# Expert dispatch of the MoE layer: smaller per-round slot count, with a second round for the overflow

A Trainium2 kernel in raw Bass, reviewed for correctness before it was run.

## The reference

~~~python
import math
import jax
import jax.numpy as jnp
from jax import lax
import numpy as np
D_MODEL = 1024
BATCH = 1
SEQ = 256
DEPTH = 2
HEAD_DIM = 64
N_MIXERS = 4
GROUP_HEADS = D_MODEL // HEAD_DIM // N_MIXERS
GROUP_WIDTH = GROUP_HEADS * HEAD_DIM
MIX_WIDTH = N_MIXERS * GROUP_WIDTH
MLA_Q_RANK = 256
MLA_KV_RANK = 128
MLA_NOPE = 64
MLA_ROPE = 32
MLA_V = HEAD_DIM
DIL_CONFIGS = ((128, 1), (512, 4), (2048, 16))
DIFF_QK = HEAD_DIM // 2
DIFF_V = HEAD_DIM
D_FF_DENSE = 2816
N_EXPERTS = 8
TOP_K = 2
D_FF_EXPERT = 3584
N_DENSE = (DEPTH + 1) // 2
N_MOE = DEPTH // 2
ROPE_THETA = 10000.0
NORM_EPS = 1e-6
BLOCK = 128
NEG_INF = -1e30
IN_SIZES = (MLA_Q_RANK, MLA_KV_RANK, MLA_ROPE,
            GROUP_WIDTH, GROUP_WIDTH, GROUP_WIDTH,
            GROUP_WIDTH, GROUP_WIDTH, GROUP_WIDTH, GROUP_HEADS,
            GROUP_WIDTH, GROUP_WIDTH, GROUP_WIDTH)
IN_WIDTH = 2724
kernel_name = 'hybrid_parallel_group_decoder'
def _rmsnorm(x, g):
    xf = x.astype(jnp.float32)
    y = xf * lax.rsqrt(jnp.mean(xf * xf, axis=-1, keepdims=True) + NORM_EPS)
    return (y * g.astype(jnp.float32)).astype(x.dtype)
def _rope(x, pos):
    half = x.shape[-1] // 2
    inv = ROPE_THETA ** (-jnp.arange(half, dtype=jnp.float32) / half)
    ang = pos.astype(jnp.float32)[:, None] * inv[None, :]
    cos = jnp.cos(ang)[None, :, None, :]
    sin = jnp.sin(ang)[None, :, None, :]
    xf = x.astype(jnp.float32)
    x1, x2 = xf[..., :half], xf[..., half:]
    return jnp.concatenate([x1 * cos - x2 * sin, x2 * cos + x1 * sin], axis=-1).astype(x.dtype)
def _q_block(t, i):
    return lax.dynamic_slice_in_dim(t, i * BLOCK, BLOCK, axis=1)
def _causal_mask(i, s_len):
    q_pos = i * BLOCK + jnp.arange(BLOCK)
    return jnp.arange(s_len)[None, :] <= q_pos[:, None]
def _masked_softmax(s, mask):
    return jax.nn.softmax(jnp.where(mask, s, NEG_INF), axis=-1)
def _causal_sweep(block_fn, s_len):
    out = lax.map(block_fn, jnp.arange(s_len // BLOCK))
    nblk, b, blk, h, dv = out.shape
    return out.transpose(1, 0, 2, 3, 4).reshape(b, nblk * blk, h, dv)
def _mla(cq, ckv, kr, g_ql, g_kvl, w_uq, w_ukv, pos):
    b, s_len, _ = cq.shape
    q = (_rmsnorm(cq, g_ql) @ w_uq).reshape(b, s_len, GROUP_HEADS, MLA_NOPE + MLA_ROPE)
    q_nope, q_rot = q[..., :MLA_NOPE], _rope(q[..., MLA_NOPE:], pos)
    kv = (_rmsnorm(ckv, g_kvl) @ w_ukv).reshape(b, s_len, GROUP_HEADS, MLA_NOPE + MLA_V)
    k_nope, v = kv[..., :MLA_NOPE], kv[..., MLA_NOPE:]
    k_rot = _rope(kr[:, :, None, :], pos)[:, :, 0]
    scale = (MLA_NOPE + MLA_ROPE) ** -0.5
    def block_fn(i):
        s = (jnp.einsum('bqhd,bkhd->bhqk', _q_block(q_nope, i), k_nope)
             + jnp.einsum('bqhd,bkd->bhqk', _q_block(q_rot, i), k_rot)).astype(jnp.float32) * scale
        p = _masked_softmax(s, _causal_mask(i, s_len))
        return jnp.einsum('bhqk,bkhd->bqhd', p.astype(v.dtype), v)
    return _causal_sweep(block_fn, s_len)
def _dilated_branch(q, k, v, window, dilation):
    b, s_len, h, dh = q.shape
    n = window // dilation
    span = n * dilation
    s_pad = -(-s_len // span) * span
    nb = s_pad // span
    def to_sub(t):
        t = jnp.pad(t, ((0, 0), (0, s_pad - s_len), (0, 0), (0, 0)))
        t = t.reshape(b, s_pad // dilation, dilation, h, dh).transpose(0, 2, 3, 1, 4)
        return t.reshape(b, dilation, h, nb, n, dh)
    def with_prev(t):
        prev = jnp.concatenate([jnp.zeros_like(t[:, :, :, :1]), t[:, :, :, :-1]], axis=3)
        return jnp.concatenate([prev, t], axis=4)
    qs = to_sub(q)
    kk, vv = with_prev(to_sub(k)), with_prev(to_sub(v))
    s = jnp.einsum('brhnid,brhnjd->brhnij', qs, kk).astype(jnp.float32) * dh ** -0.5
    i_idx = jnp.arange(n)[:, None]
    c_idx = jnp.arange(2 * n)[None, :]
    band = (c_idx >= i_idx) & (c_idx <= i_idx + n)
    valid = band[None] & ((jnp.arange(nb) > 0)[:, None, None] | (c_idx >= n)[None])
    s = jnp.where(valid, s, NEG_INF)
    m = jnp.max(s, axis=-1, keepdims=True)
    p = jnp.exp(s - m)
    l = jnp.sum(p, axis=-1, keepdims=True)
    o = jnp.einsum('brhnij,brhnjd->brhnid', p.astype(v.dtype), vv).astype(jnp.float32) / l
    lse = (m + jnp.log(l))[..., 0]
    o = o.reshape(b, dilation, h, s_pad // dilation, dh).transpose(0, 3, 1, 2, 4).reshape(b, s_pad, h, dh)[:, :s_len]
    lse = lse.reshape(b, dilation, h, s_pad // dilation).transpose(0, 3, 1, 2).reshape(b, s_pad, h)[:, :s_len]
    return o, lse
def _dilated_attention(q, k, v):
    outs, lses = [], []
    for window, dilation in DIL_CONFIGS:
        o, lse = _dilated_branch(q, k, v, window, dilation)
        outs.append(o)
        lses.append(lse)
    w = jax.nn.softmax(jnp.stack(lses, axis=0), axis=0)
    return jnp.sum(w[..., None] * jnp.stack(outs, axis=0), axis=0)
def _forgetting_attention(q, k, v, f_logit):
    s_len = q.shape[1]
    log_f = jax.nn.log_sigmoid(f_logit.astype(jnp.float32))
    c = jnp.cumsum(log_f, axis=1).transpose(0, 2, 1)
    scale = HEAD_DIM ** -0.5
    def block_fn(i):
        c_q = lax.dynamic_slice_in_dim(c, i * BLOCK, BLOCK, axis=2)
        s = jnp.einsum('bqhd,bkhd->bhqk', _q_block(q, i), k).astype(jnp.float32) * scale
        s = s + c_q[..., :, None] - c[..., None, :]
        p = _masked_softmax(s, _causal_mask(i, s_len))
        return jnp.einsum('bhqk,bkhd->bqhd', p.astype(v.dtype), v)
    return _causal_sweep(block_fn, s_len)
def _differential_attention(q, k, v, lam, g_sub, lam_init, pos):
    b, s_len, _ = q.shape
    q = _rope(q.reshape(b, s_len, 2 * GROUP_HEADS, DIFF_QK), pos).reshape(b, s_len, GROUP_HEADS, 2, DIFF_QK)
    k = _rope(k.reshape(b, s_len, 2 * GROUP_HEADS, DIFF_QK), pos).reshape(b, s_len, GROUP_HEADS, 2, DIFF_QK)
    v = v.reshape(b, s_len, GROUP_HEADS, DIFF_V)
    q1, q2 = q[..., 0, :], q[..., 1, :]
    k1, k2 = k[..., 0, :], k[..., 1, :]
    scale = DIFF_QK ** -0.5
    def block_fn(i):
        mask = _causal_mask(i, s_len)
        s1 = jnp.einsum('bqhd,bkhd->bhqk', _q_block(q1, i), k1).astype(jnp.float32) * scale
        s2 = jnp.einsum('bqhd,bkhd->bhqk', _q_block(q2, i), k2).astype(jnp.float32) * scale
        p = _masked_softmax(s1, mask) - lam * _masked_softmax(s2, mask)
        return jnp.einsum('bhqk,bkhd->bqhd', p.astype(v.dtype), v)
    o = _causal_sweep(block_fn, s_len)
    return _rmsnorm(o, g_sub) * (1.0 - lam_init)
def _swiglu(h, w_gate, w_up, w_down):
    return (jax.nn.silu(h @ w_gate) * (h @ w_up)) @ w_down
def _moe(h, w_router, w_gate, w_up, w_down):
    b, s_len, d = h.shape
    t = h.reshape(b * s_len, d)
    logits = (t @ w_router).astype(jnp.float32)
    top_val, top_idx = lax.top_k(logits, TOP_K)
    weights = jax.nn.softmax(top_val, axis=-1)
    gates = jnp.sum(jax.nn.one_hot(top_idx, N_EXPERTS, dtype=jnp.float32) * weights[..., None], axis=1)
    y = jnp.zeros((b * s_len, d), jnp.float32)
    for e in range(N_EXPERTS):
        y = y + gates[:, e:e + 1] * _swiglu(t, w_gate[e], w_up[e], w_down[e]).astype(jnp.float32)
    return y.reshape(b, s_len, d).astype(h.dtype)
def _normal(key, shape, scale):
    return jax.random.normal(key, shape, jnp.float32) * scale
def setup_inputs(seed: int = 0) -> dict:
    key = jax.random.key(seed)
    ks = jax.random.split(key, 24)
    gain = lambda k, shape: 1.0 + _normal(k, shape, 0.01)
    return {
        'x': _normal(ks[0], (BATCH, SEQ, D_MODEL), 1.0),
        'g_mix': gain(ks[1], (DEPTH, D_MODEL)),
        'w_in': _normal(ks[2], (DEPTH, D_MODEL, IN_WIDTH), D_MODEL ** -0.5),
        'b_forget': _normal(ks[3], (DEPTH, GROUP_HEADS), 0.1),
        'g_q_lat': gain(ks[4], (DEPTH, MLA_Q_RANK)),
        'g_kv_lat': gain(ks[5], (DEPTH, MLA_KV_RANK)),
        'w_uq': _normal(ks[6], (DEPTH, MLA_Q_RANK, GROUP_HEADS * (MLA_NOPE + MLA_ROPE)), MLA_Q_RANK ** -0.5),
        'w_ukv': _normal(ks[7], (DEPTH, MLA_KV_RANK, GROUP_HEADS * (MLA_NOPE + MLA_V)), MLA_KV_RANK ** -0.5),
        'lambda_q1': _normal(ks[8], (DEPTH, DIFF_QK), 0.1),
        'lambda_k1': _normal(ks[9], (DEPTH, DIFF_QK), 0.1),
        'lambda_q2': _normal(ks[10], (DEPTH, DIFF_QK), 0.1),
        'lambda_k2': _normal(ks[11], (DEPTH, DIFF_QK), 0.1),
        'g_diff_sub': gain(ks[12], (DEPTH, DIFF_V)),
        'w_out': _normal(ks[13], (DEPTH, MIX_WIDTH, D_MODEL), MIX_WIDTH ** -0.5),
        'g_ffn': gain(ks[14], (DEPTH, D_MODEL)),
        'w_ffn_gate': _normal(ks[15], (N_DENSE, D_MODEL, D_FF_DENSE), D_MODEL ** -0.5),
        'w_ffn_up': _normal(ks[16], (N_DENSE, D_MODEL, D_FF_DENSE), D_MODEL ** -0.5),
        'w_ffn_down': _normal(ks[17], (N_DENSE, D_FF_DENSE, D_MODEL), D_FF_DENSE ** -0.5),
        'w_router': _normal(ks[18], (N_MOE, D_MODEL, N_EXPERTS), D_MODEL ** -0.5),
        'w_exp_gate': _normal(ks[19], (N_MOE, N_EXPERTS, D_MODEL, D_FF_EXPERT), D_MODEL ** -0.5),
        'w_exp_up': _normal(ks[20], (N_MOE, N_EXPERTS, D_MODEL, D_FF_EXPERT), D_MODEL ** -0.5),
        'w_exp_down': _normal(ks[21], (N_MOE, N_EXPERTS, D_FF_EXPERT, D_MODEL), D_FF_EXPERT ** -0.5),
        'g_final': gain(ks[22], (D_MODEL,)),
    }
def reference(x, g_mix, w_in, b_forget, g_q_lat, g_kv_lat, w_uq, w_ukv,
              lambda_q1, lambda_k1, lambda_q2, lambda_k2, g_diff_sub, w_out,
              g_ffn, w_ffn_gate, w_ffn_up, w_ffn_down,
              w_router, w_exp_gate, w_exp_up, w_exp_down, g_final):
    b, s_len, _ = x.shape
    pos = jnp.arange(s_len)
    offsets = []
    acc = 0
    for size in IN_SIZES[:-1]:
        acc += size
        offsets.append(acc)
    for l in range(DEPTH):
        h = _rmsnorm(x, g_mix[l])
        z = h @ w_in[l]
        (cq, ckv, kr, q_b, k_b, v_b, q_c, k_c, v_c, f_c, q_d, k_d, v_d) = jnp.split(z, offsets, axis=-1)
        heads = lambda t: t.reshape(b, s_len, GROUP_HEADS, HEAD_DIM)
        y_a = _mla(cq, ckv, kr, g_q_lat[l], g_kv_lat[l], w_uq[l], w_ukv[l], pos)
        y_b = _dilated_attention(_rope(heads(q_b), pos), _rope(heads(k_b), pos), heads(v_b))
        y_c = _forgetting_attention(heads(q_c), heads(k_c), heads(v_c), f_c + b_forget[l])
        lam_init = 0.8 - 0.6 * math.exp(-0.3 * l)
        lam = (jnp.exp(jnp.sum(lambda_q1[l] * lambda_k1[l]).astype(jnp.float32))
               - jnp.exp(jnp.sum(lambda_q2[l] * lambda_k2[l]).astype(jnp.float32)) + lam_init)
        y_d = _differential_attention(q_d, k_d, v_d, lam, g_diff_sub[l], lam_init, pos)
        y = jnp.concatenate([t.reshape(b, s_len, GROUP_WIDTH).astype(x.dtype) for t in (y_a, y_b, y_c, y_d)], axis=-1)
        x = x + y @ w_out[l]
        h = _rmsnorm(x, g_ffn[l])
        if l % 2 == 0:
            x = x + _swiglu(h, w_ffn_gate[l // 2], w_ffn_up[l // 2], w_ffn_down[l // 2])
        else:
            x = x + _moe(h, w_router[l // 2], w_exp_gate[l // 2], w_exp_up[l // 2], w_exp_down[l // 2])
    return _rmsnorm(x, g_final)
_drawn_inputs = setup_inputs
def setup_inputs(seed=0):
    import zlib
    import numpy as np
    out = dict(_drawn_inputs(seed))
    spreads = {}
    factors = {'g_mix': 3.965,
     'g_q_lat': 8.0,
     'g_kv_lat': 8.0,
     'g_diff_sub': 16.034,
     'g_final': 31.929,
     'g_ffn': 5.279}
    for name, (base, spread) in spreads.items():
        noise = np.random.default_rng([zlib.crc32(name.encode()), seed]).standard_normal(out[name].shape)
        drawn = base * np.exp(spread * noise) if base else spread * noise
        out[name] = jnp.asarray(drawn.astype(out[name].dtype))
    for name, factor in factors.items():
        out[name] = (out[name] * factor).astype(out[name].dtype)
    return out
~~~

## The kernel before

This version passed the check below.

Parts that the change does not touch are left out, as marked.

~~~python
import math
from contextlib import ExitStack
import concourse.bass as bass
import numpy as np
from concourse import mybir
F32 = mybir.dt.float32
F32R = mybir.dt.float32r
I32 = mybir.dt.int32
U32 = mybir.dt.uint32
ALU = mybir.AluOpType
ACT = mybir.ActivationFunctionType
AX = mybir.AxisListType
P = 128
D_MODEL, SEQ, DEPTH = 1024, 256, 2
TILES = SEQ // P
KC = D_MODEL // P
HEADS, HEAD_DIM = 4, 64
GROUP = HEADS * HEAD_DIM
Q_RANK, KV_RANK, NOPE, ROT = 256, 128, 64, 32
QK_A = NOPE + ROT
DIFF_QK = 32
IN_WIDTH = 2724
D_FF, D_FF_EXPERT, EXPERTS = 2816, 3584, 8
EPS = 1e-6
NEG = -1e30
DIL_CONFIGS = ((128, 1), (512, 4), (2048, 16))
AUG = HEAD_DIM + 2
CQ, CKV, KR = 0, 256, 384
QB, KB_, VB = 416, 672, 928
QCOL, KCOL, VCOL, FCOL = 1184, 1440, 1696, 1952
QD, KD, VD = 1956, 2212, 2468
Z_COLS = ((0, 416), (QD, VD), (VD, IN_WIDTH), (QB, VB), (VB, KCOL), (KCOL, FCOL))
NZ = len(Z_COLS)
RING = 7
SLOT = 4096
FW = 512
FF_STEPS = -(-D_FF // FW)
EX_STEPS = D_FF_EXPERT // FW
EX_CHUNKS = 3 * EX_STEPS
assert EX_CHUNKS % RING == 0
SLOTS = 128
ROUNDS = -(-SEQ // SLOTS)
ITEMS = EXPERTS * ROUNDS
JOBS = (("D", 0, 8, 0, 128), ("D", 1, 4, 0, 256), ("D", 1, 4, 4, 256), ("A", 0, 4, 0, 128),
        ("A", 1, 4, 0, 256), ("B", 0, 4, 0, 128), ("B", 1, 4, 0, 256), ("C", 0, 4, 0, 128),
        ("C", 1, 4, 0, 256))
NJ = len(JOBS)
SCALE = {"A": QK_A ** -0.5, "B": HEAD_DIM ** -0.5, "C": 1.0, "D": DIFF_QK ** -0.5}
YCOL = {"A": 0, "B": GROUP, "C": 2 * GROUP, "D": 3 * GROUP}
D_JOBS = 3
MIXER = ["Z00", "Z01", "Z10", "Z11", "LT", "Z20", "QD", "J0", "Z21", "LM", "J1", "F1", "Z30", "J2", "F2",
         "Z31", "QA", "J3", "Z40", "J4", "Z41", "QB", "J5", "Z50", "CS", "J6", "Z51", "Y0", "QC", "J7",
         "W0", "J8", "W1", "YB", "WB", "J9", "H0", "J10", "H1", "YC"]
BATCH = {"LT": (0, 1), "QD": (2, 3), "QA": (4, 5, 6, 7), "QB": (8, 9), "CS": (10,), "Y0": (11, 12),
         "QC": (13, 14, 15, 16), "YB": (17,), "YC": (18, 19)}
NEED = {"D": 4, "A": 8, "B": 10, "C": 17}
ROPES = {"D": 0, "A": 2}
Y_FIRST, Y_REST = (6, 7, 0, 1), (2, 3)
def pt_batches(k):
    return JOBS[k][4] // P if JOBS[k][0] != "D" else 1
def spot(k, s):
    g, _, n, _, _ = JOBS[k]
    if g == "B":
        return (s % 2) * 2 + s // 2
    return (s % 4) * 2 + s // 4 if n == 8 else s
def head_blocks(k):
    g, _, n, _, nk = JOBS[k]
    heads = range(n) if g != "D" else range(0, n, 2)
    nh = len(heads)
    all_ = [(spot(k, s), kb, kb * nh + i) for kb in range(nk // P) for i, s in enumerate(heads)]
    return [all_[i:i + 4] for i in range(0, len(all_), 4)]
def pt_done(k):
    return sum(pt_batches(j) for j in range(k + 1))
CONST = {}
def _constants():
    p = np.arange(P)[:, None]
    d1 = P + p - np.arange(SEQ)[None, :]
    count = sum(((d1 >= 0) & (d1 % dil == 0) & (d1 <= win)).astype(int) for win, dil in DIL_CONFIGS)
    parts = [
        ("ident", np.eye(P)),
        ("causal", np.where(d1 >= 0, 0.0, NEG)),
        ("dilated", np.where(count > 0, np.log(np.maximum(count, 1)), NEG)),
        ("tri", (p <= np.arange(P)[None, :]).astype(float)),
        ("ones", np.ones((P, P))),
        ("iota", np.broadcast_to(np.arange(P), (P, P))),
    ]
    for half in (16, 32):
        inv = np.float32(10000.0) ** (-np.arange(half, dtype=np.float32) / np.float32(half))
        for t in range(TILES):
            ang = (np.arange(P, dtype=np.float32)[:, None] + P * t) * inv[None, :].astype(np.float32)
            parts += [(f"cos{half}_{t}", np.cos(ang)), (f"sin{half}_{t}", np.sin(ang)),
                      (f"nsin{half}_{t}", -np.sin(ang))]
    at = 0
    for name, a in parts:
        CONST[name] = (at, a.shape[1])
        at += a.shape[1]
    return np.ascontiguousarray(np.concatenate([a for _, a in parts], axis=1).astype(np.float32))
CONSTANTS = _constants()
ALL = slice(None)
def plan_chunks(w):
    chunks = []
    def rows(src):
        return src.rearrange("(c p) f -> p c f", p=P)
    for l in range(DEPTH):
        for c in range(NZ):
            a, b = Z_COLS[c]
            if c == 3:
                chunks.append([(0, (2, HEADS * QK_A), ALL, rows(w["w_uq"][l])),
                               (2 * HEADS * QK_A, (1, 2 * GROUP), ALL, rows(w["w_ukv"][l]))])
            if c == 2:
                chunks.append([(0, (KC, b - a + HEADS), slice(0, b - a), rows(w["w_in"][l][:, a:b])),
                               (0, (KC, b - a + HEADS), slice(b - a, None),
                                rows(w["w_in"][l][:, FCOL:FCOL + HEADS]))])
            else:
                chunks.append([(0, (KC, b - a), ALL, rows(w["w_in"][l][:, a:b]))])
        for h in range(2):
            chunks.append([(0, (KC, FW), ALL, rows(w["w_out"][l][:, h * FW:(h + 1) * FW]))])
        if l == 0:
            for kind, s in ff_order(FF_STEPS):
# ... lines 120 to 141 left out
UNITS = 4
EX_UNITS = 4 * EX_CHUNKS
assert EX_UNITS % UNITS == 0
FF_UNITS = 3 * D_FF // P
L_CHUNKS = NZ + 1 + 2
FF_AT = L_CHUNKS
L1_AT = L_CHUNKS + 3 * FF_STEPS
EX_AT = L1_AT + L_CHUNKS
EX_POS = {c: i for i, c in enumerate(ff_order(EX_STEPS))}
FF_POS = {c: FF_AT + i for i, c in enumerate(ff_order(FF_STEPS))}
MIXER_CHUNKS = ["Z0", "Z1", "Z2", "LM", "Z3", "Z4", "Z5", "W0", "W1"]
# ... lines 153 to 158 left out
FF_UNIT = {c: sum(ff_quarters(s) for _, s in ff_order(FF_STEPS)[:i]) for i, c in enumerate(ff_order(FF_STEPS))}
def build(nc, w, out):
# ... lines 161 to 170 left out
    EX_LAND = 16 * EX_CHUNKS // RING
    with ExitStack() as ctx:
        def sb(name, shape, dt=F32):
            return ctx.enter_context(nc.sbuf_tensor(name, shape, dt))
        def sem(name):
            return ctx.enter_context(nc.semaphore(name))
        ps = ctx.enter_context(nc.psum_tensor("ps", [P, 8, 512], F32))
        mixer_mem = ExitStack()
        def mx(name, shape, dt=F32):
            return mixer_mem.enter_context(nc.sbuf_tensor(name, shape, dt))
# ... lines 181 to 224 left out
        E = mx("E", [P, 2, 1024])
# ... lines 226 to 233 left out
        ff_act = sb("ff_act", [P, 4 * SEQ])
        xgTs = hTs[:, :, :, :].rearrange("p i c n -> p (i c n)")[:, 0:2 * KC * SLOTS].rearrange(
            "p (i c n) -> p i c n", i=2, c=KC)
        ex_actTs = acts[:, :, 0:4 * SLOTS].rearrange("p i (q n) -> p i q n", q=4)
        ex_act = ff_act[:, 0:FW]
        ex_out = ff_act[:, 0:D_MODEL]
# ... lines 240 to 358 left out
        def _(sp):
            def load(n):
                m = n - RING
                if FF_AT <= m < L1_AT:
                    kind, s = ff_order(FF_STEPS)[m - FF_AT]
                    sp.wait_ge(lo_done, FF_UNIT[(kind, s)] + ff_quarters(s))
                elif m >= 0:
                    sp.wait_ge(chunk_done, m + 1 if m < L_CHUNKS else m - L1_AT + L_CHUNKS + 1)
                for first, shape, cols, src in chunks[n]:
                    sp.dma_start(slot_view(n, first, shape)[:, :, cols], src).then_inc(slot_in[n % RING], 16)
            for t in range(TILES):
                sp.dma_start(x[:, t, :], w["x"][0].rearrange("(t p) d -> p t d", p=P)[:, t, :]).then_inc(x_in[t], 16)
            first = [(const[:, :], w["const"])]
            for name in ("g_mix", "g_ffn"):
# ... lines 373 to 381 left out
            for dst, src in first:
                sp.dma_start(dst, src).then_inc(first_in, 16)
            load(0)
            small = [(w_r[:, :, :], w["w_router"][0].rearrange("(c p) e -> p c e", p=P)),
# ... lines 386 to 391 left out
            for dst, src in small:
                sp.dma_start(dst, src).then_inc(small_in, 16)
            for n in range(1, EX_AT):
                load(n)
            gate_w = w["w_exp_gate"].rearrange("l e (c p) f -> p (l e c) f", p=P)
            up_w = w["w_exp_up"].rearrange("l e (c p) f -> p (l e c) f", p=P)
            down_w = w["w_exp_down"].rearrange("l e (q p) d -> p (l e q) d", p=P)
            FQ = D_FF_EXPERT // P
            def expert_chunk(i, e, c):
                n = EX_AT + c
                if c < RING:
                    sp.wait_ge(chunk_done, 2 * L_CHUNKS - RING + c + 1)
                sp.wait_ge(lo_done, i * EX_UNITS + (FF_UNITS + 4 * (c - RING + 1)))
                kind, s = ff_order(EX_STEPS)[c % EX_CHUNKS]
                if kind == "d":
                    dst = slot_view(n, 0, (4, D_MODEL))
                    src = down_w[:, bass.ds(e * FQ + 4 * s, 4), :]
                else:
                    dst = slot_view(n, 0, (KC, FW))
                    src = (gate_w if kind == "g" else up_w)[:, bass.ds(e * KC, KC), s * FW:(s + 1) * FW]
                sp.dma_start(dst, src).then_inc(slot_in[n % RING], 16)
            def expert_items(first):
                with sp.Fori(first, first + EXPERTS - 1) as i:
                    for c in range(1, EX_CHUNKS):
                        expert_chunk(i, i - first, c)
                    expert_chunk(i, i - first + 1, EX_CHUNKS)
                last = first + EXPERTS - 1
                for c in range(1, EX_CHUNKS):
                    expert_chunk(last, EXPERTS - 1, c)
                expert_chunk(last, 0, EX_CHUNKS)
            expert_chunk(0, 0, 0)
            expert_items(0)
            sp.wait_ge(count_done, 1)
            count = sp.value_load(most_i[0:1, 0:1], min_val=0, max_val=SEQ)
            for r in range(1, ROUNDS):
                with sp.If(count > r * SLOTS):
                    expert_items(r * EXPERTS)
            for t in range(TILES):
                sp.wait_ge(out_ready, t + 1)
                sp.dma_start(out[0].rearrange("(t p) d -> p t d", p=P)[:, t, :], x[:, t, :]).then_inc(stored, 16)
            sp.wait_ge(stored, 16 * TILES)
        @block.gpsimd
        def _(pool):
            links = [0]
            def link(ins):
                links[0] += 1
                ins.then_inc(pool_c, 1)
                pool.wait_ge(pool_c, links[0])
            def rsqrt_mean(dst, src, n, width, signal):
                link(pool.tensor_scalar(dst, src, 1.0 / n, EPS, ALU.mult, ALU.add))
                pool.tensor_tensor(dst, dst, half_neg[:, 0:width], ALU.pow).then_inc(signal, 1)
            def norm(n):
                for t in range(TILES):
                    pool.wait_ge(sq_done, TILES * n + t + 1)
                    rsqrt_mean(rstd[:, n, t:t + 1], sumsq[:, n, t:t + 1], D_MODEL, 1, rstd_done)
            def rope_b_tile(l, t):
                shape = [P, 2 * HEADS, HEAD_DIM // 2]
                v = z[:, t, QB:QB + 2 * GROUP].rearrange("p (h i d) -> p h i d", h=2 * HEADS, i=2)
                a, b = (hn[:, i, GROUP:3 * GROUP].rearrange("p (h i d) -> p h i d", h=2 * HEADS, i=2)
                        for i in range(2))
                for i in range(2):
                    pool.tensor_tensor(a[:, :, i, :], v[:, :, i, :], bc(cst(f"cos32_{t}"), 1, shape), ALU.mult)
                pool.tensor_tensor(b[:, :, 0, :], v[:, :, 1, :], bc(cst(f"nsin32_{t}"), 1, shape), ALU.mult)
                link(pool.tensor_tensor(b[:, :, 1, :], v[:, :, 0, :], bc(cst(f"sin32_{t}"), 1, shape), ALU.mult))
                pool.tensor_tensor(v, a, b, ALU.add).then_inc(rope_b[l], 1)
            def mixer(l):
                norm(2 * l)
                pool.wait_ge(lat_sq[l], 1)
                link(pool.tensor_scalar(lat_r[:, :, 0], lat_ss[:, :, 0], 1.0 / Q_RANK, EPS, ALU.mult, ALU.add))
                link(pool.tensor_scalar(lat_r[:, :, 1], lat_ss[:, :, 1], 1.0 / KV_RANK, EPS, ALU.mult, ALU.add))
                flat = lat_r[:, :, :].rearrange("p a b -> p (a b)")
                pool.tensor_tensor(flat, flat, half_neg[:, 0:4], ALU.pow).then_inc(lat_rs[l], 1)
# ... lines 464 to 470 left out
                for t in range(TILES):
                    pool.wait_ge(z_done[l], 2 * 4 + t + 1)
                    q = z[:, t, QCOL:QCOL + GROUP].rearrange("p (h d) -> p h d", h=HEADS)
                    pool.tensor_scalar(qC[:, t, :, 0:HEAD_DIM], q, HEAD_DIM ** -0.5, None, ALU.mult).then_inc(aug_done[l], 1)
                for t in range(TILES):
                    pool.wait_ge(z_done[l], 2 * 5 + t + 1)
# ... lines 477 to 484 left out
        def _(act):
# ... lines 486 to 601 left out
            def expert_items(first):
                with act.Fori(first, first + EXPERTS) as i:
                    after = tasks(EX_STEPS)
                    for c in range(1, EX_CHUNKS):
# ... lines 606 to 608 left out
                                act.wait_ge(unit_done, i * EX_UNITS + (FF_UNITS + 4 * EX_POS[("g", j)] + 4))
                                if j:
                                    act.wait_ge(actT_ps, i * EX_STEPS + j)
                                act.activation(ex_act, ps[:, 0, :], ACT.Silu).then_inc(silu_done, 1)
                            elif what == "parts":
                                act.wait_ge(actT_ps, i * EX_STEPS + (j + 1))
                                act.activation(ex_actTs[:, 0], ps[:, 4, :].rearrange("p (q n) -> p q n", q=4),
                                               ACT.Copy).then_inc(acth_done, 1)
                        if c == 1:
                            copy_selT(i + 1)
                    token_parts(i + 2)
                    expert_chunk(i, EX_CHUNKS, 0, 3)
                    act.wait_ge(unit_done, i * EX_UNITS + (FF_UNITS + EX_UNITS))
                    for h in range(2):
                        act.activation(ex_out[:, xcols(h)], ps[:, 2 + h, :], ACT.Copy).then_inc(eo_done, 1)
                    expert_chunk(i, EX_CHUNKS, 3)
            def token_parts(n):
                act.wait_ge(xg_done, n)
                act.activation(xgTs[:, 0], xgT, ACT.Copy).then_inc(xgh_done, 1)
            def copy_selT(n):
                act.wait_ge(selT_ps, n)
                act.activation(sel_gT, ps[:, 6, 0:SEQ], ACT.Copy).then_inc(selT_done, 1)
            for l in range(DEPTH):
                mixer(l)
                norm(2 * l + 1)
                if l == 0:
                    dense_ff()
            act.wait_ge(top_done, 1)
            act.activation(route[:, 1, :], route[:, 0, :], ACT.Exp).then_inc(route_exp, 1)
            token_parts(1)
            expert_items(0)
            act.wait_ge(count_done, 1)
            count = act.value_load(most_i[0:1, 0:1], min_val=0, max_val=SEQ)
            for r in range(1, ROUNDS):
                with act.If(count > r * SLOTS):
                    expert_items(r * EXPERTS)
            act.wait_ge(x_final, 1)
            act.dma_start(g_fin, w["g_final"].partition_broadcast(P)).then_inc(gfin_in, 16)
            for t in range(TILES):
                squares(2 * DEPTH, t)
        @block.vector
        def _(dve):
            links = [0]
            def link(ins):
                links[0] += 1
                ins.then_inc(dve_c, 1)
                dve.wait_ge(dve_c, links[0])
            def norm_T(n):
                for b in range(4):
                    t, half = divmod(b, 2)
                    if b == 2 and n == 1:
                        dense_chunk("g", 0, 0, 2)
                    elif b == 2 and n == 3:
                        expert_chunk(0, 0, 0, 2)
                    dve.wait_ge(hT_ps, 4 * n + b + 1)
                    g = bc(gains(n)[:, 4 * half:4 * half + 4], 2, [P, 4, P])
                    dve.tensor_tensor(hT[:, 4 * half:4 * half + 4, t * P:(t + 1) * P],
                                      ps[:, 2 + b % 2, :].rearrange("p (c n) -> p c n", c=4), g,
                                      ALU.mult).then_inc(hT_done, 1)
            def rope(v, n, half, t):
                a = tmp_a[:, 0:n * 2 * half].rearrange("p (h i d) -> p h i d", h=n, i=2)
                b = tmp_b[:, 0:n * 2 * half].rearrange("p (h i d) -> p h i d", h=n, i=2)
                for i in range(2):
                    dve.tensor_tensor(a[:, :, i, :], v[:, :, i, :],
                                      bc(cst(f"cos{half}_{t}"), 1, [P, n, half]), ALU.mult)
                dve.tensor_tensor(b[:, :, 0, :], v[:, :, 1, :],
                                  bc(cst(f"nsin{half}_{t}"), 1, [P, n, half]), ALU.mult)
                link(dve.tensor_tensor(b[:, :, 1, :], v[:, :, 0, :],
                                       bc(cst(f"sin{half}_{t}"), 1, [P, n, half]), ALU.mult))
                return dve.tensor_tensor(v, a, b, ALU.add)
            def mixer(l):
                def batch(b):
                    dve.wait_ge(bt_ps[l], b + 1)
                    return ps[:, 2 + b % 2, :]
                def latents():
                    dve.wait_ge(z_done[l], 2)
                    for t in range(TILES):
                        for i, (a, n) in enumerate(((CQ, Q_RANK), (CKV, KV_RANK))):
                            link(dve.tensor_tensor(tmp_a[:, 0:n], z[:, t, a:a + n], z[:, t, a:a + n], ALU.mult))
                            ins = dve.tensor_reduce(lat_ss[:, t, i:i + 1], tmp_a[:, 0:n], AX.X, ALU.add)
                            if (t, i) != (TILES - 1, 1):
                                link(ins)
# ... lines 691 to 698 left out
                    for t in range(TILES):
                        dve.tensor_scalar(latn[:, t, 0:Q_RANK], z[:, t, CQ:CQ + Q_RANK],
                                          lat_r[:, t, 0:1], None, ALU.mult)
                        dve.tensor_scalar(latn[:, t, Q_RANK:], z[:, t, CKV:CKV + KV_RANK],
                                          lat_r[:, t, 1:2], None, ALU.mult).then_inc(lat_done[l], 1)
                    dve.wait_ge(lat_done[l], 2)
                def rope_d(t):
# ... lines 706 to 712 left out
                def forget():
                    dve.wait_ge(z_done[l], 2 * 3)
                    f = z[:, :, FCOL:FCOL + HEADS]
                    link(dve.tensor_tensor(fg[:, 0], f, bc(b_f[:, l, :], 1, [P, TILES, HEADS]), ALU.add))
                    link(dve.tensor_scalar(fg[:, 1], fg[:, 0], 0.0, None, ALU.min))
                    link(dve.tensor_scalar(fg[:, 2], fg[:, 0], 0.0, None, ALU.max))
                    dve.tensor_tensor(fg[:, 2], fg[:, 1], fg[:, 2], ALU.subtract).then_inc(f_in[l], 1)
                def mask(k):
# ... lines 721 to 725 left out
                    dve.scalar_tensor_tensor(e, s, SCALE[g], bc(m, 1, [P, n, nk]), ALU.mult,
                                             ALU.add).then_inc(mask_done[l], 1)
                    dve.wait_ge(mask_done[l], k + 1)
                    dve.tensor_reduce(neg_max[:, k, 0:n], e, AX.X, ALU.max, negate=True).then_inc(max_done[l], 1)
                def combine(k):
# ... lines 731 to 733 left out
                    r = row_inv[:, k, 0:n].rearrange("p (m i r) -> p m i r", m=2, i=2)
                    link(dve.tensor_scalar(r[:, :, 1], r[:, :, 1], neg_lam[:, l:l + 1], None, ALU.mult))
                    e = E[:, k % 2, 0:n * nk].rearrange("p (s n) -> p s n", s=n)
                    link(dve.tensor_tensor(e, e, bc(row_inv[:, k, 0:n], 2, [P, n, nk]), ALU.mult))
                    e = E[:, k % 2, 0:n * nk].rearrange("p (m i r) -> p m i r", m=2, i=2)
                    dve.tensor_tensor(e[:, :, 0, :], e[:, :, 0, :], e[:, :, 1, :], ALU.add).then_inc(comb_done[l], 1)
                def output(k):
                    g, t, n, s0, _ = JOBS[k]
# ... lines 742 to 761 left out
                def squares_d():
# ... lines 763 to 765 left out
                    dve.tensor_reduce(d_ss[:, :], tmp_a[:, :].rearrange("p (h d) -> p h d", h=8), AX.X,
                                      ALU.add).then_inc(d_sq[l], 1)
                def norm_d():
                    dve.wait_ge(d_rs[l], 1)
# ... lines 770 to 781 left out
                for step in MIXER:
# ... lines 783 to 815 left out
                    elif step == "CS":
                        src = batch(BATCH["CS"][0])[:, 0:TILES * HEADS].rearrange("p (t h) -> p t h", t=TILES)
                        dve.tensor_copy(qC[:, :, :, HEAD_DIM], src)
                        dve.tensor_scalar(kC[:, :, :, HEAD_DIM + 1], src, -1.0, None, ALU.mult).then_inc(bt_done[l], 1)
                    elif step[0] == "J":
                        k = int(step[1:])
# ... lines 822 to 844 left out
                for t in range(TILES):
                    for h in range(2):
                        if t == 0:
                            dve.wait_ge(w_ps[l], h + 1)
                        else:
                            dve.wait_ge(chunk_done, mixer_used(l, f"W{h}"))
                        ins = dve.tensor_tensor(x[:, t, xcols(h)], x[:, t, xcols(h)], ps[:, W_BANK[h][t], :], ALU.add)
                    ins.then_inc(x_done, 1)
            def low(dst, src, high, signal):
# ... lines 854 to 866 left out
            def dense_ff():
# ... lines 868 to 889 left out
                for t in range(TILES):
# ... lines 891 to 894 left out
                    dve.tensor_tensor(x[:, t, :], x[:, t, :],
                                      ps[:, 4 + 2 * t:6 + 2 * t, :].rearrange("p a b -> p (a b)"),
                                      ALU.add).then_inc(x_done, 1)
            def router():
                expert_chunk(0, 0, 2, 4)
                dve.wait_ge(logit_ps, 1)
                link(dve.tensor_copy(logits[:, :, :].rearrange("p t e -> p (t e)"), ps[:, 0, 0:TILES * EXPERTS]))
                for t in range(TILES):
                    link(dve.max(top[:, t, :], logits[:, t, :]))
                    link(dve.max_index(top_i[:, t, :], top[:, t, :], logits[:, t, :]))
                link(dve.tensor_copy(top_f[:, :, :], top_i[:, :, :]))
                dve.tensor_tensor(route[:, 0, :], top[:, :, 1], top[:, :, 0], ALU.subtract).then_inc(top_done, 1)
                dve.wait_ge(route_exp, 1)
                link(dve.tensor_scalar(route[:, 2, :], route[:, 1, :], 1.0, None, ALU.add))
                link(dve.reciprocal(route[:, 2, :], route[:, 2, :]))
                link(dve.tensor_tensor(route[:, 3, :], route[:, 1, :], route[:, 2, :], ALU.mult))
                iota8 = cst("iota")[:, 0:EXPERTS]
                for t in range(TILES):
                    for r in range(2):
                        idx = top_f[:, t, r:r + 1]
                        link(dve.tensor_scalar(hot[:, r, t, :], iota8, idx, None, ALU.is_equal))
                        link(dve.tensor_scalar(hot[:, 2 + r, t, :], iota8, idx, route[:, 2 + r, t:t + 1],
                                               ALU.is_equal, ALU.mult))
                dve.tensor_tensor(chosen[:, :, :], hot[:, 0], hot[:, 1], ALU.add).then_inc(chosen_done, 1)
                link(dve.memset(gate[:, :, :], 0.0))
                link(dve.memset(place[:, :, :], -1.0))
                for r in range(ROUNDS):
                    link(dve.tensor_tensor(gate[:, :, r * EXPERTS:(r + 1) * EXPERTS], hot[:, 2], hot[:, 3], ALU.add))
                dve.wait_ge(count_ps, 1)
                dve.wait_ge(chosen_done, 1)
                rank = ps[:, 1, 0:TILES * EXPERTS].rearrange("p (t e) -> p t e", t=TILES)
                link(dve.tensor_tensor(place[:, :, 0:EXPERTS], rank, chosen[:, :, :], ALU.mult))
                link(dve.tensor_scalar(place[:, :, 0:EXPERTS], place[:, :, 0:EXPERTS], -1.0, None, ALU.add))
                for r in range(1, ROUNDS):
                    link(dve.tensor_scalar(place[:, :, r * EXPERTS:(r + 1) * EXPERTS], place[:, :, 0:EXPERTS],
                                           -float(r * SLOTS), None, ALU.add))
                link(dve.tensor_reduce(most[:, :], ps[:, 1, 16:16 + EXPERTS], AX.X, ALU.max))
                dve.tensor_copy(most_i[:, :], most[:, :]).then_inc(count_done, 1)
                dve.sem_inc(y_added, 4)
            def select(i, n):
                for t in range(TILES):
                    p_i = place[:, t, bass.ds(i, 1)]
                    dve.tensor_scalar(sel[:, t, :], cst("iota")[:, 0:SLOTS], p_i, None, ALU.is_equal)
                    ins = dve.tensor_scalar(sel_g[:, t, :], cst("iota")[:, 0:SLOTS], p_i,
                                            gate[:, t, bass.ds(i, 1)], ALU.is_equal, ALU.mult)
                ins.then_inc(sel_done, 1)
            def gathered(n):
                dve.wait_ge(gather_ps, n)
                if not isinstance(n, int):
                    dve.wait_ge(xgh_done, n - 1)
                dve.tensor_tensor(xgT, ps[:, 6:8, :].rearrange("p a (c n) -> p (a c) n", n=SLOTS),
                                  bc(gains(3), 2, [P, KC, SLOTS]), ALU.mult).then_inc(xg_done, 1)
                dve.wait_ge(xgh_done, n)
                low(xgTs[:, 1], xgT, xgTs[:, 0], xgT_done)
            def expert_items(first):
                with dve.Fori(first, first + EXPERTS) as i:
                    after = tasks(EX_STEPS)
                    for c in range(1, EX_CHUNKS):
                        expert_chunk(i, c)
                        for what, j in after.get(c, ()):
                            if what == "act":
                                dve.wait_ge(silu_done, i * EX_STEPS + (j + 1))
                                dve.wait_ge(unit_done, i * EX_UNITS + (FF_UNITS + 4 * EX_POS[("u", j)] + 4))
                                dve.tensor_tensor(ex_act, ex_act, ps[:, 1, :], ALU.mult).then_inc(act_done, 1)
                            elif what == "parts":
                                dve.wait_ge(acth_done, i * EX_STEPS + (j + 1))
                                low(ex_actTs[:, 1], ps[:, 4, :].rearrange("p (q n) -> p q n", q=4),
                                    ex_actTs[:, 0], actl_done)
                        if c == 1:
                            dve.wait_ge(selT_ps, i + 1)
# ... lines 965 to 972 left out
            def scattered(i, q):
                t, h = divmod(q, 2)
                dve.wait_ge(scatter_ps, i * 4 + (q + 1))
                dve.wait_ge(y_added, i * 4 + (q + 1))
                dve.tensor_tensor(x[:, t, xcols(h)], x[:, t, xcols(h)], ps[:, SCATTER[q], :],
                                  ALU.add).then_inc(y_added, 1)
            def lambdas():
                dve.wait_ge(small_in, SMALL_IN)
                for i in range(2):
                    for l in range(DEPTH):
                        link(dve.tensor_tensor(lam_junk[:, :], lam_in[:, 2 * i, l, :], lam_in[:, 2 * i + 1, l, :], ALU.mult))
                        link(dve.tensor_reduce(lam_s[:, i, l:l + 1], lam_junk[:, :], AX.X, ALU.add))
                dve.sem_inc(lam_sum, 1)
                dve.wait_ge(lam_exp, 1)
                link(dve.tensor_tensor(neg_lam[:, :], lam_s[:, 1, :], lam_s[:, 0, :], ALU.subtract))
                for l in range(DEPTH):
                    link(dve.tensor_scalar(neg_lam[:, l:l + 1], neg_lam[:, l:l + 1],
                                           -(0.8 - 0.6 * math.exp(-0.3 * l)), None, ALU.add))
            dve.wait_ge(first_in, FIRST_IN)
            dve.wait_ge(g_ps, 1)
            dve.tensor_copy(g_cols[:, :], ps[:, 7, 0:GAIN_ROWS]).then_inc(g_done, 1)
            dve.wait_ge(g_done, 1)
            for l in range(DEPTH):
                mixer(l)
                norm_T(2 * l + 1)
                if l == 0:
                    dense_ff()
            router()
            dve.wait_ge(count_done, 1)
            select(0, 1)
            gathered(1)
            expert_items(0)
            dve.wait_ge(y_added, 4 + 4 * EXPERTS)
            count = dve.value_load(most_i[0:1, 0:1], min_val=0, max_val=SEQ)
            for r in range(1, ROUNDS):
                with dve.If(count > r * SLOTS):
                    expert_items(r * EXPERTS)
                    dve.wait_ge(y_added, 4 + 4 * (r + 1) * EXPERTS)
            dve.sem_inc(x_final, 1)
            dve.wait_ge(gfin_in, 16)
            for t in range(TILES):
                dve.wait_ge(rstd_done, 2 * TILES * DEPTH + t + 1)
                dve.scalar_tensor_tensor(x[:, t, :], x[:, t, :], rstd[:, 2 * DEPTH, t:t + 1], g_fin,
                                         ALU.mult, ALU.mult).then_inc(out_ready, 1)
        @block.tensor
        def _(pe):
            def norm_T(n):
                for b in range(4):
                    t, half = divmod(b, 2)
                    pe.wait_ge(hn_done, TILES * n + t + 1)
                    if b >= 2:
                        pe.wait_ge(hT_done, 4 * n + b - 1)
                    for c in range(4):
                        k = 4 * half + c
                        ins = pe.transpose(ps[:, 2 + b % 2, c * P:(c + 1) * P],
                                           hn[:, t, k * P:(k + 1) * P], ident)
                    ins.then_inc(hT_ps, 1)
            def arrived(n):
                pe.wait_ge(slot_in[n % RING], landed[n])
            def mixer(l):
                def batch(b):
                    if b >= 2:
                        pe.wait_ge(bt_done[l], b - 1)
                    return ps[:, 2 + b % 2, :]
                def z_chunk(c, t):
                    n = mixer_chunk(l, f"Z{c}")
                    wid = Z_COLS[c][1] - Z_COLS[c][0] + (HEADS if c == 2 else 0)
                    w_c = slot_view(n, 0, (KC, wid))
                    if t == 0:
                        arrived(n)
# ... lines 1043 to 1280 left out
            def gather(n):
                pe.wait_ge(sel_done, n)
                for c in range(KC):
                    for t in range(TILES):
                        ins = pe.matmul(ps[:, 6 + c // 4, (c % 4) * SLOTS:(c % 4 + 1) * SLOTS],
                                        hn[:, t, c * P:(c + 1) * P], sel[:, t, :],
                                        start=(t == 0), stop=(t == TILES - 1))
# ... lines 1288 to 1293 left out
            def expert_items(first):
                with pe.Fori(first, first + EXPERTS) as i:
                    def unit(c, u):
                        v = FF_UNITS + 4 * c + u
# ... lines 1298 to 1331 left out
                            ins.then_inc(unit_done, 1)
                    pe.wait_ge(xgT_done, i + 1)
                    after = tasks(EX_STEPS)
                    for c, (kind, s) in enumerate(ff_order(EX_STEPS)):
                        if kind == "d":
                            if s == EX_STEPS - 1:
                                pe.wait_ge(selT_done, i + 1)
                                gather(i + 2)
                            down(s)
                        else:
                            product(kind, s)
                        for what, j in after.get(c, ()):
                            if what == "act":
                                turn(j)
                    for q in range(4):
                        t, h = divmod(q, 2)
                        pe.wait_ge(eo_done, i * 2 + (h + 1))
                        pe.matmul(ps[:, SCATTER[q], :], sel_gT[:, t * P:(t + 1) * P], ex_out[:, xcols(h)],
                                  start=True, stop=True).then_inc(scatter_ps, 1)
                    turn_selection(i + 2)
            pe.wait_ge(first_in, FIRST_IN)
            pe.transpose(ps[:, 7, 0:GAIN_ROWS], g_rows[:, :], ident[0:GAIN_ROWS, 0:GAIN_ROWS]).then_inc(g_ps, 1)
            for l in range(DEPTH):
                mixer(l)
                norm_T(2 * l + 1)
                if l == 0:
                    dense_ff()
            router()
            gather(1)
            turn_selection(1)
            expert_items(0)
            pe.wait_ge(count_done, 1)
            count = pe.value_load(most_i[0:1, 0:1], min_val=0, max_val=SEQ)
            for r in range(1, ROUNDS):
                with pe.If(count > r * SLOTS):
                    expert_items(r * EXPERTS)
LM_BANK = (6, 0)
W_BANK = ((0, 1), (4, 5))
SCATTER = (0, 1, 5, 4)
FIRST_IN = 16 * 9
SMALL_IN = 16 * 6
GAIN_AT = {"g_mix": 0, "g_ffn": DEPTH * KC, "latent": 2 * DEPTH * KC, "g_diff_sub": 2 * DEPTH * KC + 3 * DEPTH}
GAIN_ROWS = 2 * DEPTH * KC + 4 * DEPTH
_INS = ["x", "g_mix", "w_in", "b_forget", "g_q_lat", "g_kv_lat", "w_uq", "w_ukv", "lambda_q1",
        "lambda_k1", "lambda_q2", "lambda_k2", "g_diff_sub", "w_out", "g_ffn", "w_ffn_gate",
        "w_ffn_up", "w_ffn_down", "w_router", "w_exp_gate", "w_exp_up", "w_exp_down", "g_final"]
def kernel(**inputs):
    import concourse.bacc as _bacc
    from concourse.bass_utils import run_bass_kernel_spmd as _run
    nc = _bacc.Bacc("TRN2", target_bir_lowering=False, num_devices=1)
    arrays = {n: np.ascontiguousarray(inputs[n]) for n in _INS}
    arrays["const"] = CONSTANTS
    w = {n: nc.dram_tensor(f"in_{n}", a.shape, F32, kind="ExternalInput").ap() for n, a in arrays.items()}
    out = nc.dram_tensor("out", (1, SEQ, D_MODEL), F32, kind="ExternalOutput").ap()
    with nc.allow_non_contiguous_dma(reason="gains of a few kilobytes, one element per partition"):
        build(nc, w, out)
    r = _run(nc, [{f"in_{n}": a for n, a in arrays.items()}], core_ids=[0])
    return r.results[0]["out"]
~~~

## The change

The change uses only 64 of the 128 token slots in each expert round. The tail of the `iota` row becomes a sentinel, so slots 64 to 127 stay empty. The second round starts at rank 64 instead of 128, and all four engines that branch on the largest expert load compare it with 64. An ordinary routing then goes through both rounds, and the two together still hold up to 128 tokens per expert.

~~~diff
--- before.py
+++ after.py
@@ -81,9 +81,9 @@
         ("causal", np.where(d1 >= 0, 0.0, NEG)),
         ("dilated", np.where(count > 0, np.log(np.maximum(count, 1)), NEG)),
         ("tri", (p <= np.arange(P)[None, :]).astype(float)),
         ("ones", np.ones((P, P))),
-        ("iota", np.broadcast_to(np.arange(P), (P, P))),
+        ("iota", np.broadcast_to(np.where(np.arange(P)<64,np.arange(P),-50), (P, P))),
     ]
     for half in (16, 32):
         inv = np.float32(10000.0) ** (-np.arange(half, dtype=np.float32) / np.float32(half))
         for t in range(TILES):
@@ -423,9 +423,9 @@
             expert_items(0)
             sp.wait_ge(count_done, 1)
             count = sp.value_load(most_i[0:1, 0:1], min_val=0, max_val=SEQ)
             for r in range(1, ROUNDS):
-                with sp.If(count > r * SLOTS):
+                with sp.If(count > r * 64):
                     expert_items(r * EXPERTS)
             for t in range(TILES):
                 sp.wait_ge(out_ready, t + 1)
                 sp.dma_start(out[0].rearrange("(t p) d -> p t d", p=P)[:, t, :], x[:, t, :]).then_inc(stored, 16)
@@ -639,9 +639,9 @@
             expert_items(0)
             act.wait_ge(count_done, 1)
             count = act.value_load(most_i[0:1, 0:1], min_val=0, max_val=SEQ)
             for r in range(1, ROUNDS):
-                with act.If(count > r * SLOTS):
+                with act.If(count > r * 64):
                     expert_items(r * EXPERTS)
             act.wait_ge(x_final, 1)
             act.dma_start(g_fin, w["g_final"].partition_broadcast(P)).then_inc(gfin_in, 16)
             for t in range(TILES):
@@ -926,9 +926,9 @@
                 link(dve.tensor_tensor(place[:, :, 0:EXPERTS], rank, chosen[:, :, :], ALU.mult))
                 link(dve.tensor_scalar(place[:, :, 0:EXPERTS], place[:, :, 0:EXPERTS], -1.0, None, ALU.add))
                 for r in range(1, ROUNDS):
                     link(dve.tensor_scalar(place[:, :, r * EXPERTS:(r + 1) * EXPERTS], place[:, :, 0:EXPERTS],
-                                           -float(r * SLOTS), None, ALU.add))
+                                           -float(r * 64), None, ALU.add))
                 link(dve.tensor_reduce(most[:, :], ps[:, 1, 16:16 + EXPERTS], AX.X, ALU.max))
                 dve.tensor_copy(most_i[:, :], most[:, :]).then_inc(count_done, 1)
                 dve.sem_inc(y_added, 4)
             def select(i, n):
@@ -1004,9 +1004,9 @@
             expert_items(0)
             dve.wait_ge(y_added, 4 + 4 * EXPERTS)
             count = dve.value_load(most_i[0:1, 0:1], min_val=0, max_val=SEQ)
             for r in range(1, ROUNDS):
-                with dve.If(count > r * SLOTS):
+                with dve.If(count > r * 64):
                     expert_items(r * EXPERTS)
                     dve.wait_ge(y_added, 4 + 4 * (r + 1) * EXPERTS)
             dve.sem_inc(x_final, 1)
             dve.wait_ge(gfin_in, 16)
@@ -1362,9 +1362,9 @@
             expert_items(0)
             pe.wait_ge(count_done, 1)
             count = pe.value_load(most_i[0:1, 0:1], min_val=0, max_val=SEQ)
             for r in range(1, ROUNDS):
-                with pe.If(count > r * SLOTS):
+                with pe.If(count > r * 64):
                     expert_items(r * EXPERTS)
 LM_BANK = (6, 0)
 W_BANK = ((0, 1), (4, 5))
 SCATTER = (0, 1, 5, 4)
~~~

## The check

The check is the build for the chip, then a run in the instruction-level simulator with its race detector on. The run must end, and the outputs must be finite and agree with the reference within bounds. The ways it can end:

A. it passes
B. a data race: two accesses to the same memory (SBUF, PSUM or DRAM) that nothing orders, a PSUM bank conflict among them
C. a semaphore race: a wait that different increments can meet, or an increment or clear that is not ordered with a wait and can change what the wait sees
D. deadlock or hang: instructions wait on each other for ever, whether the build finds the cycle, the simulator stops, or the run times out
E. NaN or inf turns up in an output or on the way
F. wrong values: finite, but they differ from the reference by more than the check allows
G. a read of memory that was never written or still holds another tile's data, or an access out of bounds
H. the build refuses the kernel: no space, an operand or instruction that the hardware rules do not allow, or a check of the builder such as low-precision accumulation
I. the chip stops the program with an error

## The review, before the run

**Does the second round run now?** 256 tokens with top-2 give 512 assignments over 8 experts, a mean of 64. The largest load exceeds 64 unless every expert gets exactly 64. `count > r * 64` is therefore true in practice and items 8 to 15 execute. Capacity is 2 × 64 = 128 tokens per expert. The old round 0 alone held that many, so a load above 128 would now lose tokens, but that is unlikely.

**Branches.** SP, ACT, DVE and PE all test the same `most_i` word against the same constant. It is written once before `count_done`, and each engine waits on `count_done` before its `value_load`. The engines cannot disagree.

**Round 0 to round 1 hand-over.**
- SP ends round 0 with `expert_chunk(last, 0, EX_CHUNKS)`, which prefetches expert 0's first chunk. `EX_CHUNKS % RING == 0` keeps it in the same slot.
- PE calls `gather(i + 2)` and `turn_selection(i + 2)`. At i = 7 these prepare item 8, which is round 1's first item.
- ACT's `token_parts(i + 2)` waits for `xg_done` ≥ 9 at that point, and DVE gathers one item ahead in the same way.
- Visible thresholds scale with `i` (`i * EX_UNITS`, `i * EX_STEPS`, `i * 4`), so i = 8 continues the count.
- `y_added` is 4 + 32 = 36 after round 0. `scattered(8, 0)` waits for 33, and the closing wait is 4 + 64 = 68, which is reached.
- Part of this code is not shown and round 1 was probably idle before, so a small risk of a race or a hang remains.

**Shapes and space.** No tile changes shape. `SLOTS` stays 128, so PSUM banks and slot views are as before. `iota8` reads columns 0 to 7, which are unchanged. The `np.where` row broadcasts to [128, 128]. `place` and `gate` are memset before they are filled, so a look-ahead column would hold −1 and 0.

**Values of the selection.** This is the place that deserves the least trust. `select` compares `iota[0:SLOTS]` with `place` for equality, so the sentinel −50 must never be a value of `place`.
- `rank * chosen - 1` is 0, 1, 2, … for chosen tokens and −1 for the rest.
- Round 0: values are −1 or at least 0, so −50 never matches. Slots 64 to 127 are empty, as intended.
- Round 1: `place[:, :, 0:EXPERTS]` plus `-float(r * 64)`. Unchosen tokens become −65 and ranks 64 to 127 become 0 to 63, both correct. Ranks 0 to 63 become **−64 to −1**, and that range contains −50.

The token at zero-based position 14 in an expert's list has 14 − 64 = −50. It equals `iota` in all 64 columns from 64 to 127. `sel` then gathers that token into 64 slots, and `sel_g` puts its gate weight in all 64.

The gate is not zero there, because every round receives the same copy (`gate[:, :, r * EXPERTS:...] = hot[:, 2] + hot[:, 3]`). The scatter matmul contracts over all 128 slots and adds 64 × gate × expert output to `x`, on top of the correct single contribution of round 0. The total is 65 times the right amount.

Any expert with at least 15 tokens has such a token, so up to 8 rows of 256 are corrupted. `g_ffn` is scaled by about 5.3, so the expert output is comparable to the residual, and a factor of 64 swamps the row. The final RMSNorm keeps the row finite but turns it in the wrong direction. The error is about the size of the row itself, far outside rounding. The old offset of 128 was safe because `iota` held no negative number; −50 would have been safe only outside [−65, −1].

**Numerics otherwise.** Ranks are small integers, so equality in fp32 is exact and the false match is certain. Empty slots hold zeros and Silu(0) = 0. No source of inf or NaN appears.

Chances: A 4, B 4, C 2, D 4, E 1, F 83, G 1, H 1, I 0.

Forecast: F

## The result

The version gave wrong values.

~~~text
output 0 (1, 256, 1024): relative error 1.672e-01 (under 2e-2 is asked for); farthest at (0, 67, 787): -59.155208587646484 for 80.9126205444336
~~~

## The repair

A later version passed the same check. Against the failing version:

~~~diff
--- before.py
+++ after.py
@@ -76,19 +76,19 @@
     p = np.arange(P)[:, None]
     d1 = P + p - np.arange(SEQ)[None, :]
     count = sum(((d1 >= 0) & (d1 % dil == 0) & (d1 <= win)).astype(int) for win, dil in DIL_CONFIGS)
     parts = [
         ("ident", np.eye(P)),
         ("causal", np.where(d1 >= 0, 0.0, NEG)),
         ("dilated", np.where(count > 0, np.log(np.maximum(count, 1)), NEG)),
         ("tri", (p <= np.arange(P)[None, :]).astype(float)),
         ("ones", np.ones((P, P))),
-        ("iota", np.broadcast_to(np.where(np.arange(P)<64,np.arange(P),-50), (P, P))),
+        ("iota", np.broadcast_to(np.where(np.arange(P)<64,np.arange(P),1000), (P, P))),
     ]
     for half in (16, 32):
         inv = np.float32(10000.0) ** (-np.arange(half, dtype=np.float32) / np.float32(half))
         for t in range(TILES):
             ang = (np.arange(P, dtype=np.float32)[:, None] + P * t) * inv[None, :].astype(np.float32)
             parts += [(f"cos{half}_{t}", np.cos(ang)), (f"sin{half}_{t}", np.sin(ang)),
                       (f"nsin{half}_{t}", -np.sin(ang))]
     at = 0
     for name, a in parts:
~~~

## Why

The fault is a sentinel that collides with a value the kernel computes. The changed `iota` row holds 0 to 63 and then −50 in columns 64 to 127: `np.where(np.arange(P)<64,np.arange(P),-50)`. `select` fills both one-hot matrices by testing those 128 columns for equality with `place[:, t, bass.ds(i, 1)]`, so −50 disables the upper slots only if `place` never equals −50.

In round 0 it never does. `rank * chosen` minus 1 gives −1 for a token not sent to the expert and 0, 1, 2, … for those that are. For round 1 a copy of the same column is shifted by `-float(r * 64)`, that is by −64:

- Not chosen: −1 becomes −65, which matches nothing.
- Positions 64 to 127 become 0 to 63, the matches intended.
- Positions 0 to 63, already served in round 0, become −64 to −1. Position 14 becomes −50.

For an expert with at least 15 tokens, the token at zero-based position 14 therefore matches all 64 columns from 64 to 127. `sel` gathers it into 64 slots. `sel_g` writes its gate into all 64, because `gate` holds the same weights for every round: `hot[:, 2]` plus `hot[:, 3]` is copied into each block.

The scatter matmul contracts `sel_gT` with `ex_out` over the slots. It adds 64 gated copies to a token that already received its one copy in round 0, so the expert's contribution counts 65 times.

The second round runs when `count > r * 64`. With 512 assignments over 8 experts the largest load is at least 64, and above 64 unless the split is perfectly even.

At most one token per expert is struck, so at most 8 rows of 256. The final RMSNorm keeps those rows finite and at the usual size but changes their direction. The tool's farthest point fits this: −59.2 against 80.9 is a sign change at ordinary magnitude, not a blow-up.

If the relative error is a ratio of norms and the rows have about equal norm, 0.1672² × 256 is about 7.2 row units. A handful of rows each wrong by about its own size gives such a number. Token 67 is also plausible as a fifteenth member, since a token picks a given expert about one time in four.

The repair changes one number, −50 to 1000, and the check then passes. The rest of the two-round scheme is identical, so the sentinel was the whole difference. The values of `place` lie between −65 and 255 over both rounds, and 1000 lies outside that range. This cures the collision for every routing. The branch thresholds, the −64 shift and the semaphore arithmetic of items 8 to 15 are the same in the failing and the passing version, so they did not cause the failure by themselves; the −64 shift did so only together with the −50.

Neither version restores the old capacity. `ROUNDS` stays 2, so an expert holds 128 tokens where the version before held 256. A load above 128 would lose tokens silently (not run).

The evidence does not settle which rows besides 67 were wrong, which expert struck token 67, or how the tool defines its relative error. The code that forms `rank` is left out; that it counts inclusively is read from the subtraction of 1 and the `tri` constant.

## On a chip

The same harm would occur on a chip, with no error raised, because the instructions themselves compute the wrong selection. This rests on the kernel's code and on the Trainium skill's page "VectorE: DVE Perf Modes", which gives fp32 internal compute with integers exact below 2^24, so the equality with −50 is exact. The version was not run on a chip.

## The review in hindsight

The review named the cause and the letter. The deciding step was to write out every class of `place` value after the shift, instead of only the ranks the second round is meant to serve: "Ranks 0 to 63 become **−64 to −1**, and that range contains −50." It then checked that `gate` is not zero in round 1, which turns a harmless gather into 64 extra additions.

One sentence is loose: "−50 would have been safe only outside [−65, −1]". Leaving that interval is not enough. Round 0 produces values up to 255, so a sentinel of 100, for example, would match a token at position 100 there. The integers that are safe for every routing lie outside −65 to 255, which is where the repair's 1000 is.

## What to carry to other kernels

When a sentinel disables lanes of an equality test, write down the full range of the other operand for every round and every class of element, including those already served and those not selected. Choose a value outside the union of those ranges. When a shift constant changes, check again whether elements from earlier rounds still miss every lane, and whether their weight is cleared if they do not. A finite output with a sign change at normal size, after a final normalisation, can hide a contribution counted many times over.
